# A change to a kernel

A Trainium2 kernel in Tile. Each change is traced through the code before it is run; then its result is given, and at the end why.

## The inputs

From the reference program:

~~~python
D_MODEL = 1024
BATCH = 1
SEQ = 512
DEPTH = 2
MIX_WIDTH = 2 * D_MODEL
RET_WIDTH = MIX_WIDTH // 4
SSD_WIDTH = MIX_WIDTH // 2
FOX_WIDTH = MIX_WIDTH // 4
RET_HEAD_DIM = 128
RET_HEADS = RET_WIDTH // RET_HEAD_DIM
SSD_HEAD_DIM = 64
SSD_HEADS = SSD_WIDTH // SSD_HEAD_DIM
SSD_GROUPS = 2
SSD_STATE = 128
CONV_K = 4
CONV_DIM = SSD_WIDTH + 2 * SSD_GROUPS * SSD_STATE
FOX_HEAD_DIM = 64
FOX_HEADS = FOX_WIDTH // FOX_HEAD_DIM
CHUNK = 128
Q_BLOCK = 128
ROPE_BASE = 10000.0
EPS = 1e-6
IN_SIZES = (RET_WIDTH, RET_WIDTH, RET_WIDTH, RET_WIDTH,
            CONV_DIM, SSD_HEADS, SSD_WIDTH,
            FOX_WIDTH, FOX_WIDTH, FOX_WIDTH, FOX_WIDTH,
            FOX_HEADS)
N_IN = sum(IN_SIZES)
IN_OFFSETS = tuple(int(v) for v in np.cumsum(IN_SIZES)[:-1])
HEAD_DIM = 64
N_A_LAYERS = DEPTH // 2
N_B_LAYERS = DEPTH - N_A_LAYERS
MEM_LEN = 256
MEM_HEADS = 4
MEM_W = MEM_HEADS * HEAD_DIM
RWKV_HEADS = (D_MODEL - MEM_W) // HEAD_DIM
RWKV_W = RWKV_HEADS * HEAD_DIM
def setup_inputs(seed=0):
    out = dict(first_inputs(seed))
    for name, value in second_inputs(seed + 1).items():
        if name != "x":
            out[name + "_2"] = value
    return out
def setup_inputs(seed=0):
    import zlib
    import numpy as np
    out = dict(_drawn_inputs(seed))
    spreads = {}
    factors = {'norm_g': 4.22,
     'conv_b': 5.12,
     'ssd_norm_g': 6.94,
     'b_forget': 2.754,
     'ffn_pre_norm_2': 4.432,
     'mix_norm_2': 3.249,
     'ffn_post_norm_2': 5.507,
     'mem_norm_2': 8.0,
     'mem_q_norm_2': 8.0,
     'mem_k_norm_2': 8.0,
     'a_w_up_2': 4.86,
     'a_a0_2': 3.374,
     'a_kk_scale_2': 56.28,
     'a_k_a_2': 5.947,
     'a_lnx_g_2': 36.013,
     'a_lnx_b_2': 64.0,
     'b_q_norm_2': 8.0,
     'kv_norm_2': 8.0,
     'kv_k_norm_2': 8.0,
     'rel_bias_2': 13.362}
    for name, (base, spread) in spreads.items():
        noise = np.random.default_rng([zlib.crc32(name.encode()), seed]).standard_normal(out[name].shape)
        drawn = base * np.exp(spread * noise) if base else spread * noise
        out[name] = __import__('jax').numpy.asarray(drawn.astype(out[name].dtype))
    for name, factor in factors.items():
        out[name] = (out[name] * factor).astype(out[name].dtype)
    return out
~~~

## The kernel

This version passes the check below. Parts that the changes do not touch are left out, as marked.

~~~python
import math
from contextlib import ExitStack, contextmanager
from itertools import chain, islice
import numpy as np
import concourse.bass as bass
import concourse.tile as tile
from concourse import mybir
F32 = mybir.dt.float32
F32R = mybir.dt.float32r
BF16 = mybir.dt.bfloat16
I32 = mybir.dt.int32
AF = mybir.ActivationFunctionType
ALU = mybir.AluOpType
AX = mybir.AxisListType
P = 128
T = 512
NT = T // P
D = 1024
KD = D // P
FF = 2816
KF = FF // P
NEG = -1e30
RW = 768
NRT = RW // P
HD = 64
NW = (4, 2, 2)
NBA, NBB = 11, 9
IV = 1.0
DP = 2.2
DP2 = 1.0
EO = 3
def _t5_bucket(dist):
    max_exact = 16
    d_f = np.maximum(dist, 1).astype(np.float32)
    large = max_exact + (
        np.log(d_f / np.float32(max_exact)) / np.float32(math.log(2048 / max_exact)) * np.float32(16)
    ).astype(np.int32)
    large = np.minimum(large, 31)
    return np.where(dist < max_exact, dist, large)
_CST = [("ident", P), ("caus", P), ("negm", P), ("rwm", P), ("sel", P), ("bd", P), ("freq", 1)]
CST_OFF = {}
# ... lines 42 to 45 left out
CST_W = _o
UW = 896
# ... lines 48 to 60 left out
    half = 64
# ... lines 62 to 81 left out
_VEC = []
# ... lines 83 to 88 left out
VEC_OFF = {}
# ... lines 90 to 93 left out
VEC_W = _o
def _cols(v):
    return np.asarray(v).reshape(-1, P).T
def _mt(w):
    k, m = w.shape
    return np.ascontiguousarray(w.reshape(k // P, P, m // P, P).transpose(2, 1, 0, 3))
def _tm(w):
    k, n = w.shape
    return np.ascontiguousarray(w.reshape(k // P, P, n).transpose(1, 0, 2))
# ... lines 103 to 178 left out
class Prog:
    def __init__(self, tc, a, out, ctx, upto=99):
        self.tc, self.nc, self.a, self.out, self.upto = tc, tc.nc, a, out, upto
        self.sb = ctx.enter_context(tc.tile_pool(name="sb", bufs=1))
        self.dp = ctx.enter_context(tc.tile_pool(name="dp", bufs=1, space=bass.MemoryType.DRAM))
        self.n = 0
        self.ph = self.pph = None
        self.nt, self.np, self.cur = {}, {}, "G"
    @contextmanager
    def phase(self, name, t, p):
        old = self.ph, self.pph, self.nt, self.np, self.cur
        with self.tc.tile_pool(name=name, bufs=1) as self.ph, \
                self.tc.tile_pool(name=name + "_p", bufs=1, space=bass.MemoryType.PSUM) as self.pph:
            self.nt, self.np, self.cur = t, p, "G"
            yield
        self.ph, self.pph, self.nt, self.np, self.cur = old
    def weave(self, *streams):
        live = [[n, g, 0.0, c * v] for n, g, c, v in streams]
        while live:
            z = min(live, key=lambda x: x[2] / x[3])
            self.cur = z[0]
            try:
                next(z[1])
                z[2] += 1
            except StopIteration:
                live.remove(z)
        self.cur = "G"
    def name(self, s):
        self.n += 1
        return f"{s}_{self.n}"
    def own(self, s, shape=None, bufs=1, tag=None, dt=F32):
        return self.ph.tile(shape or [P, T], dt, name=self.name(s), tag=tag or s, bufs=bufs)
    def xsp(self, s="xs", dt=F32, shape=None):
        return self.sb.tile(shape or [P, T], dt, name=self.name(s), tag="xs", bufs=16)
    def xr(self, s="X", dt=F32, shape=None):
        return self.sb.tile(shape or [P, T], dt, name=self.name(s), tag="xr", bufs=KD)
    def tmp(self, s="t", dt=F32, shape=None):
        c = self.cur
        if isinstance(self.nt[c], str):
            c = self.nt[c]
        return self.own(s, shape, self.nt[c], "t" + c, dt)
    def small(self, s, shape, bufs=2, dt=F32):
        return self.sb.tile(shape, dt, name=self.name(s), tag=s, bufs=bufs)
    def keep(self, s, shape, dt=F32):
        return self.sb.tile(shape, dt, name=s, tag=s, bufs=1)
    def ps(self):
        self.np["n"] = n = self.np.get("n", 0) + 1
        return self.pw(self.np.get("dense", ("ps",))[n % len(self.np.get("dense", ("ps",)))])
    def pw(self, tag=None):
        tag = tag or "p" + self.cur
        if isinstance(self.np[tag], str):
            tag = self.np[tag]
        return self.pph.tile([P, T], F32, name=self.name(tag), tag=tag, bufs=self.np[tag])
    def tt(self, o, x, y, op):
        self.nc.vector.tensor_tensor(o, x, y, op=op)
    def mul(self, o, x, y):
        self.tt(o, x, y, ALU.mult)
    def add(self, o, x, y):
        self.tt(o, x, y, ALU.add)
    def sub(self, o, x, y):
        self.tt(o, x, y, ALU.subtract)
    def ts(self, o, x, s1, op0, s2=None, op1=None):
        if op1 is None:
            self.nc.vector.tensor_scalar(o, x, s1, None, op0=op0)
        else:
            self.nc.vector.tensor_scalar(o, x, s1, s2, op0=op0, op1=op1)
    def stt(self, o, x, s, y, op0, op1):
        self.nc.vector.scalar_tensor_tensor(o, x, s, y, op0=op0, op1=op1)
    def act(self, o, x, f, bias=None, scale=None, accum=None):
        kw = {}
        if bias is not None:
            kw["bias"] = bias
        if scale is not None:
            kw["scale"] = scale
        if accum is not None:
            kw["accum_out"] = accum
        self.nc.scalar.activation(o, x, f, **kw)
    def copy(self, o, x):
        self.nc.scalar.copy(o, x)
    def vcopy(self, o, x):
        self.nc.vector.tensor_copy(o, x)
    def mm(self, o, l, r, start=True, stop=True):
        self.nc.tensor.matmul(o, l, r, start=start, stop=stop)
    def tr(self, o, x):
        n = x.shape[0]
        self.nc.tensor.transpose(o, x, self.ident[0:n, 0:n])
    def mm3(self, o, wh, wl, xh, xl, start, stop):
        self.mm(o, wh, xh, start, False)
        self.mm(o, wh, xl, False, False)
        self.mm(o, wl, xh, False, stop)
    def vec(self, n, i=0, w=1):
        o = VEC_OFF[n][0] + i
        return self.vecs[:, o:o + w]
    def cst(self, n):
        o, w = CST_OFF[n]
        return self.csts[:, o:o + w]
    def wsplit(self, src):
        n, m = src.shape[1], src.shape[2]
        raw = self.sb.tile([P, n, m], F32, name=self.name("raw"), tag="raw", bufs=NW[0])
        self.nc.sync.dma_start(raw, src)
        hi = self.sb.tile([P, n, m], F32R, name=self.name("whi"), tag="whi", bufs=NW[1])
        self.copy(hi, raw)
        lo = self.sb.tile([P, n, m], F32R, name=self.name("wlo"), tag="wlo", bufs=NW[2])
        self.sub(lo, raw, hi.bitcast(F32))
        return hi, lo
    def split(self, hi, lo, x, g=None):
        if g is None:
            self.copy(hi, x)
            self.sub(lo, x, hi.bitcast(F32))
        else:
            self.act(hi, x, AF.Copy, scale=g)
            self.stt(lo, x, g, hi.bitcast(F32), ALU.mult, ALU.subtract)
    def newx(self):
        return [(self.xsp("xh", F32R), self.xsp("xl", F32R)) for _ in range(KD)]
    def fm(self, w, xs, ps=None, start=True, stop=True):
        if ps is None:
            ps = self.ps()
        nk = w.shape[1]
        for c in range(0, nk, 8):
            n = min(8, nk - c)
            wh, wl = self.wsplit(w[:, c:c + n])
            for k in range(n):
                h, l = xs[c + k]
                self.mm3(ps[:, 0:h.shape[-1]], wh[:, k], wl[:, k], h, l, start and c + k == 0, stop and c + k == nk - 1)
        return ps
    def tok(self, x, out, strided=False):
        nt = x.shape[-1] // P
        pt = self.pw()
        for c in range(nt):
            self.tr(pt[:, c * P:(c + 1) * P], x[:, c::nt] if strided else x[:, c * P:(c + 1) * P])
        self.copy(out, pt[:, 0:nt * P].rearrange("p (c x) -> p c x", c=nt))
    def rsqrt(self, x, shape):
        y = self.small("rsy", shape, 3)
        t = self.small("rst", shape, 2)
        yi, xi = y.bitcast(I32), x.bitcast(I32)
        self.ts(yi, xi, 1, ALU.logical_shift_right)
        self.ts(yi, yi, -1, ALU.mult, 0x5F3759DF, ALU.add)
        for _ in range(3):
            self.mul(t, y, y)
            self.stt(t, t, -0.5, x, ALU.mult, ALU.mult)
            self.stt(y, t, 1.5, y, ALU.add, ALU.mult)
        return y
    def sumsq(self, acc, x, first, g=None):
        if first:
            self.act(acc, x, AF.Square, scale=g)
        else:
            n = x.shape[-1]
            sq = self.tmp("sq")
            self.act(sq[:, 0:n], x, AF.Square, scale=g)
            self.add(acc, acc, sq[:, 0:n])
    def stat(self, k, final=False):
        if k == 0:
            self.acc = self.small("acc", [P, T], 1)
        self.sumsq(self.acc, self.X[k], k == 0)
        if final:
            if k == 0:
                self.accf = self.xsp("accf")
            self.sumsq(self.accf, self.X[k], k == 0, self.vec("final", k))
    def norm_rb(self):
        self.rb = self.bcast(self.rstd_tok(self.acc, self.col_d, 1e-6))
# ... lines 339 to 341 left out
        ps = self.pw()
# ... lines 343 to 351 left out
    def rstd_tok(self, acc, col, eps):
        nt = acc.shape[-1] // P
        ps = self.pw()
        for c in range(nt):
            self.mm(ps[:, c:c + 1], acc[:, c * P:(c + 1) * P], col)
        ms = self.small("ms", [P, NT], 2)
        self.ts(ms[:, 0:nt], ps[:, 0:nt], eps, ALU.add)
        return self.rsqrt(ms[:, 0:nt], [P, nt])
    def bcast_ps(self, tok):
        nt = tok.shape[-1]
        ps = self.pw()
        for c in range(nt):
            self.tr(ps[:, c * P:(c + 1) * P], tok[:, c:c + 1].to_broadcast([P, P]))
        return ps[:, 0:nt * P]
    def bcast(self, tok, out=None):
        ps = self.bcast_ps(tok)
        if out is None:
            out = self.small("rb", [P, T], 1)
        o = out[:, 0:ps.shape[-1]]
        self.copy(o, ps)
        return o
    def head_rstd(self, sqs, eps, nt, floor=None):
        n = len(sqs)
        ps = self.pw()
        for i, s in enumerate(sqs):
            for c in range(nt):
                o = (c * n + i) * 2
                self.mm(ps[:, o:o + 2], s[:, c * P:(c + 1) * P], self.bd2)
        w = nt * n * 2
        ms = self.small("hms", [P, 64], 2)
        self.ts(ms[:, 0:w], ps[:, 0:w], eps, ALU.add)
        y = self.rsqrt(ms[:, 0:w], [P, w])
        return y.rearrange("p (c i h) -> p c i h", c=nt, i=n)
    def head_bcast(self, y, tag=None):
        nt = y.shape[1]
        ps = self.pw(tag)
        yb = self.tmp("yb", shape=[P, nt, 2, HD])
        self.copy(yb, y.unsqueeze(3).to_broadcast([P, nt, 2, HD]))
        for c in range(nt):
            self.tr(ps[:, c * P:(c + 1) * P], yb[:, c].rearrange("p h x -> p (h x)"))
        return ps
    def setup(self):
# ... lines 394 to 415 left out
        self.xd = self.dp.tile([KD, P, T], F32, name="xd", tag="xd")
    def memkv(self, l, blk):
        nc, a = self.nc, self.a
        mem = [self.tmp("mem", shape=[P, 2, 256]) for _ in range(4)]
        for i in range(4):
            nc.sync.dma_start(mem[i], a["mem"][:, 2 * i:2 * i + 2])
        mt = [mem[k // 2][:, k % 2] for k in range(KD)]
        acc = self.own("macc", [P, 256])
        for k in range(KD):
            self.sumsq(acc, mt[k], k == 0)
        rb = self.bcast(self.rstd_tok(acc, self.col_d, 1e-6), self.own("memrb", [P, 256]))
        xs = []
        for k in range(KD):
            t = blk("memh", F32R, [P, 2, 256])
            self.split(t[:, 0], t[:, 1], mt[k], self.vec(f"memg{l}", k))
            xs.append((t[:, 0], t[:, 1]))
        yield
        gk = self.small("gk", [P, 1])
        self.stt(gk, self.vec(f"mk{l}"), 0.125, self.vec(f"mq{l}"), ALU.mult, ALU.mult)
        self.mk = kt = (self.kvp if l else self.mp).tile([P, 2, 256], F32, name=f"mkT{l}", tag="mkT")
        self.mv = v = (self.kvp if l else self.mp).tile([P, 2, 256], F32, name=f"mv{l}", tag="mv")
        sqs = []
        for m in range(2):
            ps = self.fm(a[f"mwkv{l}"][m], xs)
            self.mul(kt[:, m], ps[:, 0:256], rb)
            sq = self.tmp("sq", shape=[P, 256])
            self.act(sq, kt[:, m], AF.Square)
            sqs.append(sq)
            yield
        y = self.head_rstd(sqs, 1e-6, 2)
        for m in range(2):
            ps = self.fm(a[f"mwkv{l}"][2 + m], xs)
            vt = self.tmp("vt", shape=[P, 256])
            self.mul(vt, ps[:, 0:256], rb)
            self.tok(vt, v[:, :, m * P:(m + 1) * P])
            pb = self.head_bcast(y[:, :, m])
            self.stt(kt[:, m], kt[:, m], gk, pb[:, 0:256], ALU.mult, ALU.mult)
            yield
# ... lines 454 to 479 left out
    def silu2(self, out, ps):
        th = self.tmp("th")
        self.act(th, ps, AF.Tanh, scale=0.5)
        self.stt(out, th, 1.0, ps, ALU.add, ALU.mult)
    def modulation(self, l):
# ... lines 485 to 494 left out
        for part in (1, 0, 2):
            acc = self.own("macc", [P, 1024])
            for k in range(KD):
                w = self.sb.tile([P, 1024], F32, name=self.name("wad"), tag="raw", bufs=NW[0])
# ... lines 499 to 510 left out
    def mixer(self, l, xold, last):
        nc, a = self.nc, self.a
        X = self.X
# ... lines 514 to 528 left out
        xs = self.newx()
# ... lines 530 to 534 left out
        W = a[f"win{l}"]
# ... lines 536 to 539 left out
        def attn():
            for i in range(4):
                yield from self.fox(l, i, W, xs)
            for h in range(4):
                yield from self.retention(l, h, W, xs)
# ... lines 545 to 548 left out
        WO = a[f"wout{l}"]
# ... lines 550 to 552 left out
        new = []
# ... lines 554 to 575 left out
    def ssd(self, l, W, xs):
        nc, a = self.nc, self.a
        bA = lambda s, shape=None: self.own(s, shape, NBA, "bA")
        ps = self.fm(W[0], xs)
# ... lines 580 to 608 left out
        self.drow = drow = self.dp.tile([24, T], F32, name=f"drow{l}", tag=f"drow{l}")
# ... lines 610 to 629 left out
        def conv(m, i, o):
            ps = self.fm(W[m], xs)
            u = self.own("u", [P, T + 4], 2, "pad")
            nc.gpsimd.memset(u[:, 0:3], 0.0)
            self.copy(u[:, 3:T + 3], ps)
            y, th = self.tmp("cv"), self.tmp("th")
            self.act(y, ps, AF.Identity, scale=cw[:, 36 + i:37 + i], bias=cw[:, 48 + i:49 + i])
            for k in (2, 1, 0):
                self.stt(y, u[:, k:k + T], cw[:, 12 * k + i:12 * k + i + 1], y, ALU.mult, ALU.add)
            self.act(th, y, AF.Tanh)
            self.stt(o, th, 1.0, y, ALU.add, ALU.mult)
            return o
        acc2 = self.own("acc2")
        for g in range(2):
# ... lines 644 to 668 left out
            S = [None]
# ... lines 670 to 686 left out
            for i in range(4):
# ... lines 688 to 691 left out
                for hh in range(2):
# ... lines 693 to 697 left out
                    M = self.tmp("M", shape=[P, NT, P])
# ... lines 699 to 784 left out
    def rot(self, ps, o):
        t = self.tmp("rt")
        self.copy(t[0:HD], ps[HD:P])
        self.copy(t[HD:P], ps[0:HD])
        self.mul(o, ps, self.cos)
        self.mul(t, t, self.sin)
        self.add(o, o, t)
# ... lines 792 to 801 left out
        rv = bB("rv", [P, NT, P])
# ... lines 803 to 831 left out
    def norm_gain(self, g):
        xs = self.newx()
        for k in range(KD):
            self.split(*xs[k], self.X[k], g(k))
        return xs
    def norm_whole(self, g):
        self.norm_rb()
        xs = self.newx()
        for k in range(KD):
            t = self.tmp("h")
            self.stt(t, self.X[k], self.vec(g, k), self.rb, ALU.mult, ALU.mult)
            self.split(*xs[k], t)
        return xs
    def ffn(self, l, nm, first=False, spill=False, final=False, stat=True, hook=None):
        X, a = self.X, self.a
        if first:
            fg = self.small("fg", [P, 8])
            self.mul(fg, self.vec("final", 0, 8), self.vec(f"{nm}{l}", 0, 8))
            xs = self.norm_gain(lambda k: fg[:, k:k + 1])
            self.norm_rb2()
        else:
            xs = self.norm_gain(lambda k: self.vec(f"{nm}{l}", k))
            if stat:
                self.norm_rb()
        rb = self.rb
        W1, W2 = a[f"{nm}1_{l}"], a[f"{nm}2_{l}"]
        for half in range(2):
            hs = []
            for m in range(half * KF // 2, (half + 1) * KF // 2):
                p0 = self.fm(W1[m], xs)
                p1 = self.fm(W1[KF + m], xs)
                gt, th, up = self.tmp("gt"), self.tmp("th"), self.tmp("up")
                self.mul(gt, p0, rb)
                self.act(th, gt, AF.Tanh, scale=0.5)
                self.mul(up, p1, rb)
                self.stt(gt, th, 1.0, gt, ALU.add, ALU.mult)
                self.mul(up, up, gt)
                hh, hl = (self.own("hs", bufs=26, tag="hs", dt=F32R) for _ in range(2))
                self.split(hh, hl, up)
                hs.append((hh, hl))
            if first and half == 0:
                r1 = self.bcast(self.r1t, self.own("r1"))
                for k in range(KD):
                    self.stt(X[k], X[k], self.vec("final", k), r1, ALU.mult, ALU.mult)
            for m in range(KD):
                if half and hook and m == 2:
                    next(hook)
                ps = self.fm(W2[m][:, half * KF // 2:(half + 1) * KF // 2], hs)
                self.stt(X[m], ps, 0.25, X[m], ALU.mult, ALU.add)
                if half and not final:
                    self.stat(m)
                if half and spill:
                    self.nc.sync.dma_start(self.xd[m], X[m])
                if half and final:
                    self.nc.sync.dma_start(self.out[:, m], X[m])
    def memattn(self, qt, alloc, out):
        nc = self.nc
        sqs = []
        for q in qt:
            s = self.tmp("sq")
            self.act(s, q, AF.Square)
            sqs.append(s)
        rq = self.own("mrq", [P, NT, 2, 2])
        self.vcopy(rq, self.head_rstd(sqs, 1e-6, NT))
        yield
        for i in range(2):
            rl = self.own("mrl", [P, NT, 2], 2)
            PT = [None, None]
            for hh in range(2):
# ... lines 901 to 904 left out
                for q2 in range(2):
# ... lines 906 to 911 left out
                    for c in range(2):
                        qb = 2 * q2 + c
                        self.stt(st[:, qb, 1:2], st[:, qb, 0:1], -1.0, rq[:, qb, i, hh:hh + 1], ALU.mult, ALU.mult)
                        self.act(p[:, c], pS[:, c * 256:(c + 1) * 256], AF.Exp, bias=st[:, qb, 1:2], scale=rq[:, qb, i, hh:hh + 1],
                                 accum=st[:, qb, 2:3])
                    Ps.append(p)
                    yield
                nc.vector.reciprocal(rl[:, :, hh:hh + 1], st[:, :, 2:3])
                for kb in range(2):
                    pT = self.pw()
                    for qb in range(NT):
                        self.tr(pT[:, qb * P:(qb + 1) * P], Ps[qb // 2][:, qb % 2, kb * P:(kb + 1) * P])
                    (self.copy if kb else self.vcopy)(PT[hh][kb], pT)
                yield
            po = self.pw("o" + self.cur)
# ... lines 927 to 931 left out
            t = self.tmp("mo")
            self.copy(t, po)
            self.mul(t, t, self.head_bcast(rl))
            self.split(mh, ml, t)
            out.append((mh, ml))
            yield
    def shifted(self, m, o):
        ps = self.fm(self.a["awin"][m], self.xs)
        self.act(o, ps, AF.Copy, scale=self.mu1[:, m:m + 1])
        self.stt(o[:, 1:T], ps[:, 0:T - 1], self.vec("mu", m), o[:, 1:T], ALU.mult, ALU.add)
        return o
    def loras(self):
        self.mu1 = self.mp.tile([P, 20], F32, name="mu1", tag="mu1")
        self.ts(self.mu1, self.vec("mu", 0, 20), -1.0, ALU.mult, 1.0, ALU.add)
        self.lo = lo = self.shifted(0, self.xr("lo"))
        self.act(lo[0:HD], lo[0:HD], AF.Tanh)
        self.gl = gl = self.shifted(1, self.mp.tile([P, T], F32, name="gl", tag="gl"))
        self.act(gl, gl, AF.Tanh, scale=0.5)
        self.ts(gl, gl, 0.5, ALU.mult, 0.5, ALU.add)
    def rwkv(self):
        nc, a, X = self.nc, self.a, self.X
        self.np["dense"] = ("ps", "py")
        xs = self.xs
        self.cur = "A"
        W = a["awin"]
        NCH = T // HD
        CE = -0.5 * math.exp(-0.5)
        NU = 12 * NCH
        cv = lambda t: t.rearrange("p (c x) -> p c x", c=NCH)
        hs = [slice(0, HD), slice(HD, P)]
        scan = self.xr("scan")
        nc.sync.dma_start(scan, a["scan"])
        hka, ka1, hw0, ha0 = (self.own(s, [P, 6]) for s in ("hka", "ka1", "hw0", "ha0"))
# ... lines 965 to 971 left out
        self.stt(cen, self.cst("bd"), -1.0 / HD, self.ident, ALU.mult, ALU.add)
        lo, gl, shifted = self.lo, self.gl, self.shifted
        BK, KR, ECs, VT, qm = [], [], [], [], []
        ascr = self.dp.tile([12, NCH, HD, HD], F32, name="ascr", tag="ascr")
        def keys(i0, i1):
            for i in range(i0, i1):
                k = shifted(2 + i, self.tmp("k"))
                wup = self.own("wup", [P, P], 2)
                nc.sync.dma_start(wup, a["wup"][:, i * P:(i + 1) * P])
                pw = self.pw()
                self.mm(pw, wup[0:HD], lo[0:HD])
                lw = self.tmp("lw")
                self.act(lw, pw, AF.Tanh, bias=hw0[:, i:i + 1], scale=0.5)
                self.act(lw, lw, AF.Identity, bias=colce, scale=CE)
                pa = self.pw()
                self.mm(pa, wup[HD:P], lo[HD:P])
                th = self.tmp("aa")
                self.act(th, pa, AF.Tanh, bias=ha0[:, i:i + 1], scale=0.5)
                sq = self.tmp("sq")
                self.act(sq, k, AF.Square, scale=self.vec("kks", i))
                ps = self.pw()
                for c in range(NT):
                    self.mm(ps[:, 2 * c:2 * c + 2], sq[:, c * P:(c + 1) * P], self.bd2)
                ms = self.small("hms", [P, 64], 2)
                self.ts(ms[:, 0:8], ps[:, 0:8], float(HD), ALU.mult, 1e-36, ALU.max)
                y = self.rsqrt(ms[:, 0:8], [P, 8])
                self.ts(y, y, 1e12, ALU.min)
                G = self.tmp("G")
                nc.vector.tensor_tensor_scan(G, scan, lw, 0.0, op0=ALU.mult, op1=ALU.add)
                pb = self.head_bcast(y.rearrange("p (c h) -> p c h", h=2))
                kk = lw
                self.stt(kk, k, self.vec("kks", i), pb, ALU.mult, ALU.mult)
                self.act(sq, th, AF.Identity, bias=ka1[:, i:i + 1], scale=hka[:, i:i + 1])
                self.mul(k, k, sq)
                self.stt(th, th, 1.0, kk, ALU.add, ALU.mult)
                bk = self.own("bk", [P, NCH, 2, HD], 7)
                kr = self.own("kr", [P, NCH, 2, HD], NRT)
                ec = self.own("ec", [P, NCH], NRT)
                self.act(ec, cv(G)[:, :, HD - 1], AF.Exp)
                ECs.append(ec)
                self.act(kr[:, :, 1], cv(G), AF.Exp)
                self.act(G, G, AF.Exp, scale=-1.0)
                self.stt(bk[:, :, 0], cv(th), 0.5, cv(G), ALU.mult, ALU.mult)
                self.copy(kr[:, :, 0, 0:1], cv(kk)[:, :, 0:1])
                self.mul(kr[:, :, 0, 1:HD], cv(kk)[:, :, 1:HD], kr[:, :, 1, 0:HD - 1])
                self.mul(bk[:, :, 1], cv(k), cv(G))
                BK.append(bk)
                KR.append(kr)
                for hh in range(2):
                    pA = self.pw()
                    for c in range(NCH):
                        self.mm(pA[0:HD, c * HD:(c + 1) * HD], bk[hs[hh], c, 0], kr[hs[hh], c, 0])
                    At = self.tmp("At", shape=[P, NCH, HD])
                    self.mul(At[0:HD], cv(pA[0:HD]), self.cst("rwm")[0:HD, 0:HD].unsqueeze(1).to_broadcast([HD, NCH, HD]))
                    nc.sync.dma_start(ascr[2 * i + hh].rearrange("c s t -> s c t"), At[0:HD])
                yield
        def memq():
            for i in range(2):
                q = self.xr("qm")
                self.copy(q, self.fm(W[20 + i], xs))
                qm.append(q)
                yield
        def rv():
            for i in range(NRT):
                r_ = shifted(8 + i, self.tmp("r"))
                self.mul(KR[i][:, :, 1], KR[i][:, :, 1], cv(r_))
                yield
                VT.append(shifted(14 + i, self.xr("v")))
                yield
        tscr = self.dp.tile([2, 2, NU, 32, 32], F32, name="tscr", tag="tscr")
        def inverse(z):
            af = ascr[6 * z:6 * z + 6].rearrange("h c s t -> (h c) s t")
            Ai, Ti = (self.own(s, [P, 32, 32], 6, "t4") for s in ("Ai", "Ti"))
            for b in range(2):
                nc.sync.dma_start(Ai[48 * b:48 * b + 48], af[:, 32 * b:32 * b + 32, 32 * b:32 * b + 32])
            nc.gpsimd.memset(Ti[0:NU], 0.0)
            nc.gpsimd.memset(Ti[0:NU].rearrange("p s t -> p (s t)")[:, 0:1024:33], 1.0)
            for s in range(31):
                n, w = 31 - s, s + 1
                tm = self.own("tm", [P, 256])
                tv = tm[0:NU, 0:n * w].rearrange("p (t c) -> p t c", t=n)
                self.mul(tv, Ai[0:NU, s, s + 1:32].unsqueeze(2).to_broadcast([NU, n, w]),
                         Ti[0:NU, s, 0:w].unsqueeze(1).to_broadcast([NU, n, w]))
                self.sub(Ti[0:NU, s + 1:32, 0:w], Ti[0:NU, s + 1:32, 0:w], tv)
                if s % 4 == 3:
                    yield
            self.vcopy(Ai[0:NU], Ti[0:NU].rearrange("p s t -> p t s"))
            nc.sync.dma_start(tscr[z, 0], Ti[0:NU])
            nc.sync.dma_start(tscr[z, 1], Ai[0:NU])
            yield
        ts_ = tscr.rearrange("z k (b h c) s t -> z k b h c s t", b=2, c=NCH)
        rvg = rv()
        st = [dict() for _ in range(NRT)]
        def prep(i):
            d, vt = st[i], VT[i]
            d["SV"] = SV = self.own("SV", [P, NCH, P], 6, "t4")
            pv = self.pw()
            for c in range(NT):
# ... lines 1070 to 1074 left out
            rr = self.tmp("rr")
            self.stt(cv(rr), KR[i][:, :, 1], self.vec("rk", i), BK[i][:, :, 1], ALU.mult, ALU.mult)
            pbo = self.pw()
            self.mm(pbo, self.cst("bd"), rr)
# ... lines 1079 to 1082 left out
            for c4 in range(2):
                pb = self.pw()
                for c in range(4):
                    self.tr(pb[:, c * P:(c + 1) * P], BK[i][:, 4 * c4 + c].rearrange("p a b -> p (a b)"))
                (self.copy if c4 else self.vcopy)(bkt[:, 4 * c4:4 * c4 + 4], pb.rearrange("p (c x) -> p c x", c=4))
            yield
            big = self.own("PR", [P, 2, NCH, HD], 6, "t4")
            d["PR"] = PR = [big[:, hh] for hh in range(2)]
            PA = [self.tmp("PA", shape=[P, NCH, HD]) for _ in range(2)]
# ... lines 1092 to 1128 left out
        def chain(i):
            d = st[i]
            SV, TT, BV, PR, bkt = d["SV"], d["TT"], d["BV"], d["PR"], d["bkt"]
            d["py"] = py = self.pw("py")
            S = None
            for c in range(NCH):
                rhs = BV[:, c * HD:(c + 1) * HD]
                if S is not None:
                    p1 = self.pw()
                    for r in hs:
                        self.mm(p1[r, 0:HD], KR[i][r, c, 0], S[r])
                    self.add(rhs, rhs, p1[:, 0:HD])
                p2 = self.pw()
                for r in hs:
                    self.mm(p2[r, 0:HD], TT[r, c], rhs[r])
                self.act(SV[0:HD, c, 0:HD], p2[0:HD, 0:HD], AF.Copy, scale=-1.0)
                self.ts(SV[0:HD, c, HD:P], p2[HD:P, 0:HD], -1.0, ALU.mult)
                Sn = None
                if c < NCH - 1:
                    p3 = self.pw()
                    for r in hs:
                        self.mm(p3[r, 0:HD], bkt[:, c, r], SV[:, c, r])
                    e = ECs[i][:, c:c + 1]
                    Sn = self.own("Sn", [P, HD], 8)
                    if S is None:
                        self.ts(Sn, p3[:, 0:HD], e, ALU.mult)
                    else:
                        Se = self.own("Se", [P, HD], 4)
                        self.act(Se, S, AF.Copy, scale=e)
                        self.stt(Sn, p3[:, 0:HD], e, Se, ALU.mult, ALU.add)
                for hh, r in enumerate(hs):
                    o = py[r, c * HD:(c + 1) * HD]
                    if S is not None:
                        self.mm(o, S[r], KR[i][r, c, 1], True, False)
                    self.mm(o, SV[:, c, r], PR[hh][:, c], S is None, True)
                S = Sn
                yield
        def fin(i):
            py, vt = st[i]["py"], VT[i]
            y, sq = self.tmp("y"), self.tmp("sq")
            self.copy(y, py)
            self.act(sq, y, AF.Square)
            rt = self.head_rstd([sq], 64e-5, NT)
            pg = self.pw()
            gup = self.own("gup", [P, P], 2, "wup")
            nc.sync.dma_start(gup, a["gup"][:, i * P:(i + 1) * P])
            self.mm(pg, gup, gl)
            gg = self.tmp("gg")
            self.copy(gg, pg)
            pb = self.head_bcast(rt[:, :, 0])
            self.mul(y, y, pb)
            self.stt(y, y, self.vec("lng", i), vt, ALU.mult, ALU.add)
            self.mul(y, y, gg)
            m = self.own("kr", [P, 2, T], NRT, "kr", F32R)
            self.split(m[:, 0], m[:, 1], y)
            mix[i if i < 4 else i + 2] = (m[:, 0], m[:, 1])
        def memout():
            i = 4
            for z in self.memattn(qm, lambda s, dt: self.own(s, [P, T], 7, "bk", dt), mmix):
                while mmix and i < 6:
                    mix[i] = mmix.pop(0)
                    i += 1
                yield
            while mmix:
                mix[i] = mmix.pop(0)
                i += 1
        def wout(m, k0, k1, new):
            ps = self.fm(a["awout"][m][:, k0:k1], mix[k0:k1])
            if new:
                xo = self.tmp("xo")
                nc.sync.dma_start(xo, self.xd[m])
                self.X[m] = self.xr()
                self.add(self.X[m], xo, ps)
            else:
                self.add(self.X[m], self.X[m], ps)
        def early():
            for m in range(6):
                wout(m, 0, 6, True)
                yield
        self.X = [None] * KD
        mix, mmix = [None] * KD, []
        preps = [prep(i) for i in range(NRT)]
        mem, out = memout(), early()
        def first():
            for i in range(2):
                next(rvg)
                yield
            for i in range(2):
                next(preps[0])
                next(rvg)
                yield
            yield from memq()
        for _ in keys(0, 3):
            pass
        self.weave(("A", inverse(0), 8, IV), ("A", first(), 6, 1.0))
        self.np["dense"] = ("ps",)
        self.cur = "B"
        for _ in preps[0]:
            pass
        k2, i2 = keys(3, 6), inverse(1)
        for i in range(NRT):
            cg = chain(i)
            for s in range(NCH):
                self.cur = "A"
                next(cg)
                self.cur = "B"
                if s < 5 and i + 1 < NRT:
                    next(preps[i + 1], None)
                if s == 1 and i:
                    fin(i - 1)
                if s in (3, 6):
                    next(rvg, None)
                if i == 0 and s in (1, 4, 7):
                    next(k2)
                if i == 1:
                    next(i2)
                if 1 < i < 5:
                    if s in (1, 2, 4, 5, 7):
                        next(mem, None)
                    if i == 4 and s == 3:
                        for _ in mem:
                            pass
                if i > 4 or i == 4 and s > 3:
                    if s % 2:
                        next(out, None)
        fin(NRT - 1)
        for _ in out:
            pass
        self.cur = "G"
        for m in range(KD):
            if m < 6:
                wout(m, 6, 8, False)
            else:
                wout(m, 0, 8, True)
            self.stat(m)
    def sharedkv(self, mk):
        a = self.a
        xs = self.norm_gain(lambda k: self.vec("kvg", k))
        self.norm_rb()
        rb = self.rb
        gk = self.small("gk", [P, 1])
        self.stt(gk, self.vec("kvk"), 0.125, self.vec("bq"), ALU.mult, ALU.mult)
        self.dk, self.dv = [], []
        def keys(m):
            k = self.kvp.tile([P, T], F32, name=f"dk{m}", tag=f"dk{m}", bufs=1)
            self.mul(k, self.fm(a["kvkw"][m], xs), rb)
            sq = self.tmp("sq")
            self.act(sq, k, AF.Square)
            self.dk.append(k)
            return self.head_rstd([sq], 1e-6, NT)
        def values(m):
            vt = self.tmp("vt")
            self.mul(vt, self.fm(a["kvvw"][m], xs), rb)
            v = self.kvp.tile([P, NT, P], F32, name=f"dv{m}", tag=f"dv{m}", bufs=1)
            self.tok(vt, v, m > 1)
            self.dv.append(v)
        for m in range(6):
            y = keys(m)
            next(mk, None)
            values(m)
            pb = self.head_bcast(y[:, :, 0])
            self.stt(self.dk[m], self.dk[m], gk, pb, ALU.mult, ALU.mult)
    def biasrows(self):
# ... lines 1292 to 1295 left out
        self.bscr = self.dp.tile([4, UW], F32, name="bscr", tag="bscr")
# ... lines 1297 to 1303 left out
    def biastile(self, h, rev):
        ht, bt = self.tmp("ht"), self.own("bias", [P, T], 4)
        row = self.bscr[h]
        for o, w, c in ((0, 256, 0), (384, P, 256), (640, P, 384)):
            self.nc.sync.dma_start(ht[:, c:c + w], bass.AP(row.tensor, row.offset + o, [[1, P], [1, w]]))
        ps = self.pw()
        self.mm(ps, rev, ht)
        self.copy(bt, ps)
        return bt
    def dilpair(self, i, q, out, sel):
# ... lines 1314 to 1326 left out
        L = []
        for hh in range(2):
            r = slice(hh * HD, hh * HD + HD)
            LA, LB = self.own("LA", [P, NT, 256], 4), self.own("LB", [P, NT, 256], 4)
# ... lines 1331 to 1381 left out
        for part, blks in ((0, blkA), (1, blkB)):
            for z in (blks[0:4], blks[4:]):
                PT = []
# ... lines 1385 to 1414 left out
    def dilq(self, ms):
        for m in ms:
            self.dq[m] = t = self.xr("dq")
            self.mul(t, self.fm(self.a["bwq"][m], self.xs), self.rb)
            yield
    def dilated(self):
        nc, a = self.nc, self.a
        q, mix, mmix = self.dq, {}, []
        sel = self.own("dsel", [P, T + 4 + P])
        nc.sync.dma_start(sel, a["dsel"])
        def wout(m, ks):
            k0 = ks[0]
            ps = self.fm(a["bwout"][m][:, k0:k0 + len(ks)], [([mix[0]] + mmix + [mix.get(1)])[k] for k in ks])
            if k0 == 0:
                xo = self.tmp("xo")
                nc.sync.dma_start(xo, self.xd[m])
                self.X[m] = self.xr()
                self.add(self.X[m], xo, ps)
            else:
                self.add(self.X[m], self.X[m], ps)
        def second():
            yield from self.dilq((1, 3, 5))
            yield from self.dilpair(1, q, mix, sel)
        def rest():
            yield from self.dilq((6, 7))
            yield from self.memattn([q[6], q[7]], lambda s, dt: self.xsp(s, dt), mmix)
            while 0 not in mix:
                yield
            for m in range(EO):
                wout(m, [0, 1, 2])
                yield
        self.X = [None] * KD
        self.weave(("A", self.dilpair(0, q, mix, sel), 12, DP), ("C", second(), 15, 1.0), ("B", rest(), 15 + EO, DP2))
        for m in range(KD):
            wout(m, [3] if m < EO else [0, 1, 2, 3])
            self.stat(m)
    def run(self):
# ... lines 1452 to 1455 left out
        for k in range(KD):
            x = self.xr()
            nc.sync.dma_start(x, a["x"][:, k])
            self.X.append(x)
        pf = dict(t={"G": 6}, p={"ps": 4, "pG": 2})
        with self.phase("mixer", {"A": 5, "B": 5, "G": 2}, {"ps": 3, "pA": 2, "pB": 2, "oB": 1, "pG": "pB"}):
            for l in range(2):
                if u > 3 + l:
                    self.mixer(l, [a["x"][:, m] for m in range(KD)] if l == 0 else self.xd, l == 1)
        mem = lambda s, dt, shape: self.own(s, shape, KD, "memh", dt)
        if u > 5:
            with self.tc.tile_pool(name="mkv0", bufs=1) as self.mp:
                with self.phase("ffn0", **pf):
                    mk = self.memkv(0, mem)
                    self.ffn(0, "pre", True, spill=True, hook=mk)
                    self.xs = self.norm_whole("mix0")
                    if u > 6:
                        self.loras()
                    for _ in mk:
                        pass
                if u > 6:
                    with self.phase("rwkv", {"A": 10, "B": "A", "G": "A"},
                                    {"ps":2,"pA":2,"pB":3,"oB":"pB","py":1,"pG":"pB"}):
                        self.rwkv()
        if u > 7:
            with self.tc.tile_pool(name="kv", bufs=1) as self.kvp:
                with self.phase("ffn1", **pf):
                    self.ffn(0, "post")
                    if u > 8:
                        self.sharedkv(self.memkv(1, mem))
                    if u > 9:
                        self.biasrows()
                        self.ffn(1, "pre", spill=True, stat=False)
                    if u > 10:
                        self.xs = self.norm_gain(lambda k: self.vec("mix1", k))
                        self.norm_rb()
                        self.dq = {}
                        for _ in self.dilq((0, 2, 4)):
                            pass
                if u > 10:
                    with self.phase("dil", {"A": 6, "B": 9, "C": "A", "G": "B"},
                                    {"ps": 2, "pA": 2, "oA": 2, "pB": 2, "oB": "pB", "pC": "pA", "oC": "oA", "pG": "pB"}):
                        self.dilated()
# ... lines 1499 to 1504 left out
def _c2(c1):
    v = np.float32(2 * math.pi - c1)
    i = int(np.array(v).view(np.int32)) & ~0xFFF
    return float(np.array(i, np.int32).view(np.float32))
def body(tc, a, out, upto=99):
    with ExitStack() as ctx:
        Prog(tc, a, out, ctx, upto).run()
def kernel(**inputs):
# ... lines 1513 to 1516 left out
    for name, arr in prep(inputs).items():
        arr = np.ascontiguousarray(arr)
        arrays[f"in_{name}"] = arr
        aps[name] = nc.dram_tensor(f"in_{name}", arr.shape, mybir.dt.from_np(arr.dtype), kind="ExternalInput").ap()
    out = nc.dram_tensor("out_0", (P, KD, T), F32, kind="ExternalOutput").ap()
# ... lines 1522 to 1527 left out
~~~

## The check

Each version is built for the chip and then run in the instruction-level simulator with its race detector on. The run must end, and the outputs must be finite and agree with the reference within bounds. A version can fail by a data race, a semaphore race, a deadlock, NaN or inf, wrong values, a read of memory that it has not written, or a refusal by the build. The simulator fills memory that was never written with NaN and refuses most reads of bytes that still belong to an earlier tile. Tile gives a tile its slot at its first write; tiles of one tag take their slots in the order in which the code first writes them, while other ready work may be reordered; a deadlock over slots is found when the kernel is built.

## Change 1, to the kernel above

~~~diff
--- before.py
+++ after.py
@@ -29,6 +29,10 @@
 DP = 2.2
 DP2 = 1.0
 EO = 3
+QF = (4, 2, 2, 2, 2, 3)
+NE = 6
+MK = 3
+HK = 1
 def _t5_bucket(dist):
     max_exact = 16
     d_f = np.maximum(dist, 1).astype(np.float32)
@@ -258,7 +262,7 @@
     def vcopy(self, o, x):
         self.nc.vector.tensor_copy(o, x)
     def mm(self, o, l, r, start=True, stop=True):
-        self.nc.tensor.matmul(o, l, r, start=start, stop=stop)
+        self.last = self.nc.tensor.matmul(o, l, r, start=start, stop=stop)
     def tr(self, o, x):
         n = x.shape[0]
         self.nc.tensor.transpose(o, x, self.ident[0:n, 0:n])
@@ -290,9 +294,7 @@
             self.stt(lo, x, g, hi.bitcast(F32), ALU.mult, ALU.subtract)
     def newx(self):
         return [(self.xsp("xh", F32R), self.xsp("xl", F32R)) for _ in range(KD)]
-    def fm(self, w, xs, ps=None, start=True, stop=True):
-        if ps is None:
-            ps = self.ps()
+    def fms(self, w, xs, ps, start=True, stop=True):
         nk = w.shape[1]
         for c in range(0, nk, 8):
             n = min(8, nk - c)
@@ -300,6 +302,12 @@
             for k in range(n):
                 h, l = xs[c + k]
                 self.mm3(ps[:, 0:h.shape[-1]], wh[:, k], wl[:, k], h, l, start and c + k == 0, stop and c + k == nk - 1)
+                yield
+    def fm(self, w, xs, ps=None, start=True, stop=True):
+        if ps is None:
+            ps = self.ps()
+        for _ in self.fms(w, xs, ps, start, stop):
+            pass
         return ps
     def tok(self, x, out, strided=False):
         nt = x.shape[-1] // P
@@ -874,7 +882,7 @@
                 for k in range(KD):
                     self.stt(X[k], X[k], self.vec("final", k), r1, ALU.mult, ALU.mult)
             for m in range(KD):
-                if half and hook and m == 2:
+                if half and hook and m == HK:
                     next(hook)
                 ps = self.fm(W2[m][:, half * KF // 2:(half + 1) * KF // 2], hs)
                 self.stt(X[m], ps, 0.25, X[m], ALU.mult, ALU.add)
@@ -935,10 +943,14 @@
             self.split(mh, ml, t)
             out.append((mh, ml))
             yield
-    def shifted(self, m, o):
-        ps = self.fm(self.a["awin"][m], self.xs)
+    def shifts(self, m, o):
+        ps = self.ps()
+        yield from self.fms(self.a["awin"][m], self.xs, ps)
         self.act(o, ps, AF.Copy, scale=self.mu1[:, m:m + 1])
         self.stt(o[:, 1:T], ps[:, 0:T - 1], self.vec("mu", m), o[:, 1:T], ALU.mult, ALU.add)
+    def shifted(self, m, o):
+        for _ in self.shifts(m, o):
+            pass
         return o
     def loras(self):
         self.mu1 = self.mp.tile([P, 20], F32, name="mu1", tag="mu1")
@@ -975,7 +987,8 @@
         ascr = self.dp.tile([12, NCH, HD, HD], F32, name="ascr", tag="ascr")
         def keys(i0, i1):
             for i in range(i0, i1):
-                k = shifted(2 + i, self.tmp("k"))
+                k = self.tmp("k")
+                yield from self.shifts(2 + i, k)
                 wup = self.own("wup", [P, P], 2)
                 nc.sync.dma_start(wup, a["wup"][:, i * P:(i + 1) * P])
                 pw = self.pw()
@@ -1024,20 +1037,22 @@
                     At = self.tmp("At", shape=[P, NCH, HD])
                     self.mul(At[0:HD], cv(pA[0:HD]), self.cst("rwm")[0:HD, 0:HD].unsqueeze(1).to_broadcast([HD, NCH, HD]))
                     nc.sync.dma_start(ascr[2 * i + hh].rearrange("c s t -> s c t"), At[0:HD])
-                yield
         def memq():
             for i in range(2):
                 q = self.xr("qm")
                 self.copy(q, self.fm(W[20 + i], xs))
                 qm.append(q)
                 yield
-        def rv():
-            for i in range(NRT):
-                r_ = shifted(8 + i, self.tmp("r"))
-                self.mul(KR[i][:, :, 1], KR[i][:, :, 1], cv(r_))
-                yield
-                VT.append(shifted(14 + i, self.xr("v")))
-                yield
+        def rvs(z):
+            for y, i in z:
+                if y == "r":
+                    r_ = self.tmp("r")
+                    yield from self.shifts(8 + i, r_)
+                    self.mul(KR[i][:, :, 1], KR[i][:, :, 1], cv(r_))
+                else:
+                    v = self.xr("v")
+                    yield from self.shifts(14 + i, v)
+                    VT.append(v)
         tscr = self.dp.tile([2, 2, NU, 32, 32], F32, name="tscr", tag="tscr")
         def inverse(z):
             af = ascr[6 * z:6 * z + 6].rearrange("h c s t -> (h c) s t")
@@ -1060,7 +1075,6 @@
             nc.sync.dma_start(tscr[z, 1], Ai[0:NU])
             yield
         ts_ = tscr.rearrange("z k (b h c) s t -> z k b h c s t", b=2, c=NCH)
-        rvg = rv()
         st = [dict() for _ in range(NRT)]
         def prep(i):
             d, vt = st[i], VT[i]
@@ -1141,6 +1155,7 @@
                 p2 = self.pw()
                 for r in hs:
                     self.mm(p2[r, 0:HD], TT[r, c], rhs[r])
+                d["last"] = self.last
                 self.act(SV[0:HD, c, 0:HD], p2[0:HD, 0:HD], AF.Copy, scale=-1.0)
                 self.ts(SV[0:HD, c, HD:P], p2[HD:P, 0:HD], -1.0, ALU.mult)
                 Sn = None
@@ -1192,8 +1207,9 @@
             while mmix:
                 mix[i] = mmix.pop(0)
                 i += 1
-        def wout(m, k0, k1, new):
-            ps = self.fm(a["awout"][m][:, k0:k1], mix[k0:k1])
+        def wouts(m, k0, k1, new):
+            ps = self.ps()
+            yield from self.fms(a["awout"][m][:, k0:k1], mix[k0:k1], ps)
             if new:
                 xo = self.tmp("xo")
                 nc.sync.dma_start(xo, self.xd[m])
@@ -1201,33 +1217,37 @@
                 self.add(self.X[m], xo, ps)
             else:
                 self.add(self.X[m], self.X[m], ps)
-        def early():
-            for m in range(6):
-                wout(m, 0, 6, True)
+        def dense():
+            yield from rvs([("v", 2)])
+            yield from keys(3, 6)
+            yield from rvs([(y, i) for i in (3, 4, 5) for y in "rv"])
+            while mix[5] is None:
                 yield
+            for m in range(NE):
+                yield from wouts(m, 0, 6, True)
         self.X = [None] * KD
         mix, mmix = [None] * KD, []
         preps = [prep(i) for i in range(NRT)]
-        mem, out = memout(), early()
+        mem, fill = memout(), dense()
         def first():
-            for i in range(2):
-                next(rvg)
-                yield
-            for i in range(2):
+            yield from rvs([("r", 0), ("v", 0)])
+            for y in "rv":
                 next(preps[0])
-                next(rvg)
-                yield
+                yield from rvs([(y, 1)])
             yield from memq()
+            yield from rvs([("r", 2)])
         for _ in keys(0, 3):
             pass
-        self.weave(("A", inverse(0), 8, IV), ("A", first(), 6, 1.0))
+        self.weave(("A", inverse(0), 8, IV), ("A", first(), 42, 1.0))
         self.np["dense"] = ("ps",)
         self.cur = "B"
         for _ in preps[0]:
             pass
-        k2, i2 = keys(3, 6), inverse(1)
+        i2 = inverse(1)
         for i in range(NRT):
             cg = chain(i)
+            while i + 1 < NRT and len(VT) < i + 2:
+                next(fill)
             for s in range(NCH):
                 self.cur = "A"
                 next(cg)
@@ -1236,10 +1256,6 @@
                     next(preps[i + 1], None)
                 if s == 1 and i:
                     fin(i - 1)
-                if s in (3, 6):
-                    next(rvg, None)
-                if i == 0 and s in (1, 4, 7):
-                    next(k2)
                 if i == 1:
                     next(i2)
                 if 1 < i < 5:
@@ -1248,18 +1264,16 @@
                     if i == 4 and s == 3:
                         for _ in mem:
                             pass
-                if i > 4 or i == 4 and s > 3:
-                    if s % 2:
-                        next(out, None)
+                with self.tc.issue_after(st[i]["last"].ins):
+                    for _ in range(QF[i]):
+                        next(fill, None)
         fin(NRT - 1)
-        for _ in out:
+        for _ in fill:
             pass
         self.cur = "G"
         for m in range(KD):
-            if m < 6:
-                wout(m, 6, 8, False)
-            else:
-                wout(m, 0, 8, True)
+            for _ in wouts(m, 6 if m < NE else 0, 8, m >= NE):
+                pass
             self.stat(m)
     def sharedkv(self, mk):
         a = self.a
@@ -1469,6 +1483,8 @@
                     mk = self.memkv(0, mem)
                     self.ffn(0, "pre", True, spill=True, hook=mk)
                     self.xs = self.norm_whole("mix0")
+                    for _ in range(MK):
+                        next(mk)
                     if u > 6:
                         self.loras()
                     for _ in mk:
~~~

### Trace

1. The diff, hunk by hunk.
- New constants `QF = (4, 2, 2, 2, 2, 3)`, `NE = 6`, `MK = 3`, `HK = 1`.
- `mm` stores the matmul's return value in `self.last`.
- `fm` is split: generator `fms` yields after each `mm3`. It touches tags `raw`, `whi`, `wlo` and one PSUM tile.
- `ffn` calls the hook at `m == HK` (1, formerly 2).
- `shifted` is driven by generator `shifts` (tag `ps`).
- `keys` takes `k` through `shifts` and loses its trailing `yield`; it writes `BK`, `KR`, `ECs` and DRAM `ascr`.
- `rv` becomes `rvs` (tags `tA`, `xr`; list `VT`).
- `chain` stores `d["last"]`.
- `wout` and `early` become `wouts` and `dense`; `first` is rearranged, and its weave count is 42.
- The main loop drops the explicit `next(rvg)`, `next(k2)` and `next(out)` calls, adds a guard on `len(VT)`, and pulls `QF[i]` items from `fill` under `issue_after`.
- The tail of `rwkv` uses `wouts`.
- `run` takes three `next(mk)` before `loras`.

2. `HK` and `MK`. `memkv` yields once after `xs`, twice in the key loop and twice in the value loop, five in all. The hook takes one and `for _ in range(MK)` takes three, so no StopIteration arises and the final `for _ in mk` takes the rest. At the hook the four `mem` tiles plus an `sq` fit the six slots of `tG`. After the third `next`, `y` of tag `rsy` (3 buffers) stays live across `loras`, which calls no `rsqrt`. Closed.

3. PSUM and weight slots while a generator is suspended. `dense` holds one open `ps` tile out of 2, and one `whi`/`wlo` pair out of 2. `fin`, `chain` and `inverse` use `pw` tags `pA`, `pB` and `py`, and none calls `fm`. Parts of `prep` and `memattn` are left out; their printed lines use `pw`. Each PSUM bank belongs to one tile, so another tile's start flag does not clear the open group's bits: the Trainium skill's PSUM page limits the clear to the output's own bank. In `first`, the alternating `("ps","py")` tiles are all finished when the weave ends, before `d["py"] = py = self.pw("py")`. Closed.

4. Tiles named early. `k = self.tmp("k")`, `r_` and `v` are created before `shifts`, but their first write is `self.act(o, ps, AF.Copy, ...)` at its end. They therefore take no slot while the matmuls are suspended. After that write, the rest of one `keys` trip runs without a yield.

5. Tag `xr`, 8 slots. `lo`, `scan`, `v0`, `v1`, `qm0`, `qm1`, `v2` and `v3` fill it. `v4` and `v5` follow `keys(3, 6)`, after the last reads of `lo` and `scan`. The new `X` tiles follow the end of `mem`, when `qm` and the early `v` tiles are done. Program order frees each slot in time.

6. `issue_after`. The edge goes from later TensorE instructions of the fill back to the `p2` matmul already traced in the same step. It points backwards in program order and makes no cycle by itself.

7. Yields per projection. `w` is `a["awin"][m]`, contracted against the 8 pairs of `self.xs`, so `nk = 8` and `shifts` yields 8 times. The weave count confirms it: r0, v0, r1, v1 and r2 give 40, and `memq` gives 2, which is the printed 42.

8. What `dense` has done by each pull. It starts with `yield from rvs([("v", 2)])` and then `yield from keys(3, 6)`.
- Pulls 1 to 8 issue the eight `mm3` groups of v2.
- Pull 9 runs v2's `act`, `stt` and `VT.append`, then the first `mm3` of key 3.
- Pulls 9 to 16 cover key 3's matmuls. Pull 17 runs key 3's tail and the first matmul of key 4.
- Pulls 17 to 24 cover key 4. Pull 25 runs its tail and starts key 5.
- Pulls 25 to 32 cover key 5's eight `mm3` groups. Pull 33 would run key 5's tail.

The tail is everything after `yield from self.shifts(2 + i, k)`, including `nc.sync.dma_start(ascr[2 * i + hh].rearrange("c s t -> s c t"), At[0:HD])`. For `i = 5` it writes `ascr[10]` and `ascr[11]`.

9. Pulls made before chain 1. At `i = 0` the guard asks `len(VT) < 2`. `VT` holds v0 and v1 from `first`, so the guard pulls nothing. Eight steps at `QF[0] = 4` give 32 pulls, so `fill` stops exactly at key 5's eighth yield, its tail still pending. At `i = 1` the guard asks `len(VT) < 3`. v2 was appended at pull 9, so again nothing is pulled.

10. Is key 5's tail traced before `inverse(1)` loads its matrices? At `i = 1, s = 0` the order is `next(cg)`, `next(preps[2], None)`, then `if i == 1: next(i2)`, and only then the `issue_after` block with `next(fill, None)`. The first `next(i2)` enters `inverse(1)`: `af = ascr[6:12].rearrange(...)` and two `nc.sync.dma_start(Ai[48 * b:48 * b + 48], af[...])`. These read `ascr[6]` to `ascr[11]`. Keys 3 and 4 have written 6 to 9; `ascr[10]` and `ascr[11]` are written by pull 33, later in the same step.

11. Could another line write them first? `ascr` is one DRAM tile with a single writer, the line in `keys`. `keys(0, 3)` covers heads 0 to 5. The old code took `next(k2)` at `s` 1, 4 and 7 of `i = 0`, each running to the `yield` after the tail, so all three tails preceded `i2`; the removed lines carried that order. The new guard watches only `VT`. Tile derives dependencies from trace order, so the later write becomes a write after a read and waits for the load instead of feeding it. No schedule supplies the bytes.

12. The consequence. For `h` = 4 and 5 of the group, `(h c)` gives partitions 32 to 47 of each half of `Ai` (32–47 and 80–95), filled from never-written DRAM, which the simulator fills with NaN. The `mul` with `Ai[0:NU, s, s + 1:32]` and the `sub` into `Ti` would consume them next, and `tscr[1]` would carry them on.

13. Remaining places. `wouts` for `m < 6` reads `mix[0..5]`. By the printed yields `mem` is exhausted at `i = 4, s = 3`, after `fin(3)` at `s = 1`, so `while mix[5] is None` guards them properly. The tail covers `k` 6 to 8 for `m < NE` and 0 to 8 otherwise, which matches.

14. Forecast. Slots, banks and the added edges close. The fault met first is certain on every schedule: the first trip of `inverse(1)` loads heads 10 and 11 of `ascr` one pull before key 5 writes them. The expected result is a read of never-written memory; the same fault could be reported as the NaN it produces.

Verdict before the run: it reads memory that it has not written, or goes out of bounds (chance of passing: 4 in 100).

### Result

The version produced NaN or inf.

~~~text
NonfiniteError: ascr_11216 has 16384 nan elements, 33.33333333333333%
~~~

## Trying a fix

Steps 9 to 12 found this fault. The count fits: the `ascr` loads of `inverse(1)` cover 6 * 8 * 32 * 32 = 49152 elements per half; heads 10 and 11 supply 16384, or 33.33%. A guard must complete key 5 before `i2` starts.

~~~diff
--- before.py
+++ after.py
@@ -1249,4 +1249,6 @@
             while i + 1 < NRT and len(VT) < i + 2:
                 next(fill)
+            while i == 1 and len(BK) < NRT:
+                next(fill)
             for s in range(NCH):
                 self.cur = "A"
~~~

`BK` reaches six only in key 5's tail, which has no yield before its `ascr` stores, so one extra pull puts both stores ahead of the first `next(i2)`. Tile then makes the loads wait. That pull also issues r3's first group, still one open `ps` tile. v3, v4 and v5 are appended at pulls 49, 65 and 81, just in time. The remaining risk is slot pressure in the left-out part of `prep`, or a race that the NaN hid. Chance of passing: 85 in 100.

The patched version passed the check.

The run confirms the order: with key 5's stores traced first, the check passes; the patched version was not run on a chip. The patch cures the fault and adds no explicit edge; it also traces pull 33 ahead of chain 1's first step, which the loads do not need. It makes pull 33 outside `issue_after`, so key 5's tail and r3's first group lose the added edge. Placing `next(i2)` behind the fill block would likewise put pull 33 first; that was not tried.

## Why change 1 failed

The rule comes from the code: the lines that fill `ascr` must be traced before the lines that load it, since Tile takes dependencies from trace order. The removed `next(k2)` at `s in (1, 4, 7)` of `i = 0` protected these lines before the change.

The result on a chip would be at risk too: by the code's order it would invert whatever DRAM held for those heads (not run).

The trace in hindsight. The forecast was right about the cause; the check named it as NaN, which step 14 had put second, behind a never-written read. Steps 8 to 10 decided it, and their recount holds.

One slip: step 3 says "`fin`, `chain` and `inverse` use `pw` tags"; the printed `inverse` takes no PSUM tile at all, only tags `t4` and `tm`. Step 3 also leaned on `prep` and `memattn`, partly left out. The slots, banks and `issue_after` edges of steps 2 to 6 are supported by the patched version, which passes and keeps them, except that pull 33 there carries no such edge.

To carry over. When explicit calls to a producer generator are replaced by a pull budget, count the pulls until its last write and compare them with the first traced read; a guard on one list such as `VT` need not cover another product such as `ascr`.
